# Reordered output products in the halved feed-forward, with the P1 partial carried into P2's PSUM bank

A Trainium2 kernel in Tile, reviewed for correctness before it was run.

## The reference

~~~python
import jax, jax.numpy as jnp
from jax import lax
import numpy as np
D_MODEL = 1024
BATCH = 1
SEQ = 512
DEPTH = 2
HEAD_DIM = 64
CONV_CH = 256
CONV_WIDTH = 3
HGRN_HEADS = 4
HGRN_DK = 64
HGRN_DV = 64
HGRN_QK = HGRN_HEADS * HGRN_DK
HGRN_WIDTH = HGRN_HEADS * HGRN_DV
CHUNK = 64
FOX_HEADS = 8
FOX_WIDTH = FOX_HEADS * HEAD_DIM
Q_BLOCK = 128
MIX_WIDTH = CONV_CH + HGRN_WIDTH + FOX_WIDTH
MIX_IN_SIZES = (CONV_CH, CONV_CH, CONV_CH,
                HGRN_QK, HGRN_QK, HGRN_WIDTH, HGRN_WIDTH,
                FOX_WIDTH, FOX_WIDTH, FOX_WIDTH, FOX_HEADS)
MIX_IN = sum(MIX_IN_SIZES)
D_FF = 2816
EPS = 1e-6
MASK_VALUE = -1e30
kernel_name = "hybrid_parallel_conv_hgrn2_fox_macaron"
def rms_norm(x, gain):
    xf = x.astype(jnp.float32)
    inv = lax.rsqrt(jnp.mean(xf * xf, axis=-1, keepdims=True) + EPS)
    return (xf * inv).astype(x.dtype) * gain
def swiglu(h, w_in, w_out):
    gate, up = jnp.split(h @ w_in, 2, axis=-1)
    return (jax.nn.silu(gate) * up) @ w_out
def short_conv_mixer(x_in, b_gate, c_gate, conv_w):
    u = c_gate * x_in
    taps = conv_w[:, None, :].astype(u.dtype)
    y = lax.conv_general_dilated(u, taps, window_strides=(1,),
                                 padding=((CONV_WIDTH - 1, 0),),
                                 dimension_numbers=('NWC', 'WIO', 'NWC'),
                                 feature_group_count=CONV_CH)
    return b_gate * y
def hgrn2_mixer(q, f_logit, v, g, lb, out_gain):
    f32 = jnp.float32
    bsz, seqlen, _ = q.shape
    n_chunks = seqlen // CHUNK
    z = f_logit.astype(f32)
    lb = lb.astype(f32)
    log_f = jax.nn.log_sigmoid(z) + jnp.log1p(lb * jnp.exp(-z))
    k = (1.0 - lb) * jax.nn.sigmoid(-z)
    def to_chunks(t, d):
        return t.astype(f32).reshape(bsz, n_chunks, CHUNK, HGRN_HEADS, d).transpose(1, 0, 3, 2, 4)
    qc, kc, lfc = to_chunks(q, HGRN_DK), to_chunks(k, HGRN_DK), to_chunks(log_f, HGRN_DK)
    vc = to_chunks(v, HGRN_DV)
    causal = jnp.tril(jnp.ones((CHUNK, CHUNK), dtype=bool))[:, :, None]
    def step(state, inp):
        qb, kb, vb, lfb = inp
        bcum = jnp.cumsum(lfb, axis=-2)
        rel = bcum[..., :, None, :] - bcum[..., None, :, :]
        decay = jnp.where(causal, jnp.exp(jnp.where(causal, rel, 0.0)), 0.0)
        scores = jnp.einsum('bhtd,bhsd,bhtsd->bhts', qb, kb, decay)
        o = (jnp.einsum('bhts,bhsv->bhtv', scores, vb)
             + jnp.einsum('bhtd,bhdv->bhtv', qb * jnp.exp(bcum), state))
        b_last = bcum[..., -1:, :]
        state = (jnp.exp(b_last[..., 0, :])[..., None] * state
                 + jnp.einsum('bhsd,bhsv->bhdv', kb * jnp.exp(b_last - bcum), vb))
        return state, o
    s0 = jnp.zeros((bsz, HGRN_HEADS, HGRN_DK, HGRN_DV), f32)
    _, o = lax.scan(step, s0, (qc, kc, vc, lfc))
    o = o.transpose(1, 0, 3, 2, 4).reshape(bsz, seqlen, HGRN_HEADS, HGRN_DV)
    gate = g.astype(f32).reshape(bsz, seqlen, HGRN_HEADS, HGRN_DV)
    o = rms_norm(o, out_gain) * jax.nn.silu(gate)
    return o.reshape(bsz, seqlen, HGRN_WIDTH).astype(q.dtype)
def fox_mixer(q, k, v, f_logit, f_bias, q_gain, k_gain):
    f32 = jnp.float32
    bsz, seqlen, _ = q.shape
    def heads(t):
        return t.reshape(bsz, seqlen, FOX_HEADS, HEAD_DIM).transpose(0, 2, 1, 3)
    qh = rms_norm(heads(q), q_gain) * (HEAD_DIM ** -0.5)
    kh = rms_norm(heads(k), k_gain)
    vh = heads(v)
    log_f = jax.nn.log_sigmoid((f_logit + f_bias).astype(f32))
    cum = jnp.cumsum(log_f, axis=1).transpose(0, 2, 1)
    kpos = jnp.arange(seqlen)
    def block(i):
        start = i * Q_BLOCK
        qb = lax.dynamic_slice_in_dim(qh, start, Q_BLOCK, axis=2)
        cb = lax.dynamic_slice_in_dim(cum, start, Q_BLOCK, axis=2)
        qpos = start + jnp.arange(Q_BLOCK)
        s = (jnp.einsum('bhqd,bhkd->bhqk', qb, kh).astype(f32)
             + (cb[..., :, None] - cum[..., None, :]))
        s = jnp.where(qpos[:, None] >= kpos[None, :], s, MASK_VALUE)
        p = jax.nn.softmax(s, axis=-1)
        return jnp.einsum('bhqk,bhkd->bhqd', p.astype(vh.dtype), vh)
    o = lax.map(block, jnp.arange(seqlen // Q_BLOCK))
    return o.transpose(1, 0, 3, 2, 4).reshape(bsz, seqlen, FOX_WIDTH)
def setup_inputs(seed: int = 0) -> dict:
    key = jax.random.key(seed)
    ks = jax.random.split(key, 17)
    nrm = jax.random.normal
    f32 = jnp.float32
    return {
        "x": nrm(ks[0], (BATCH, SEQ, D_MODEL), f32),
        "ffn1_norm": 1.0 + 0.02 * nrm(ks[1], (DEPTH, D_MODEL), f32),
        "ffn1_w_in": nrm(ks[2], (DEPTH, D_MODEL, 2 * D_FF), f32) * D_MODEL ** -0.5,
        "ffn1_w_out": nrm(ks[3], (DEPTH, D_FF, D_MODEL), f32) * D_FF ** -0.5,
        "mix_norm": 1.0 + 0.02 * nrm(ks[4], (DEPTH, D_MODEL), f32),
        "w_mix_in": nrm(ks[5], (DEPTH, D_MODEL, MIX_IN), f32) * D_MODEL ** -0.5,
        "conv_w": nrm(ks[6], (DEPTH, CONV_WIDTH, CONV_CH), f32) * CONV_WIDTH ** -0.5,
        "hgrn_lb_logits": nrm(ks[7], (DEPTH, HGRN_QK), f32),
        "hgrn_out_gain": 1.0 + 0.02 * nrm(ks[8], (DEPTH, HGRN_DV), f32),
        "fox_q_gain": 1.0 + 0.02 * nrm(ks[9], (DEPTH, HEAD_DIM), f32),
        "fox_k_gain": 1.0 + 0.02 * nrm(ks[10], (DEPTH, HEAD_DIM), f32),
        "fox_f_bias": 2.0 + 0.5 * nrm(ks[11], (DEPTH, FOX_HEADS), f32),
        "w_mix_out": nrm(ks[12], (DEPTH, MIX_WIDTH, D_MODEL), f32) * MIX_WIDTH ** -0.5,
        "ffn2_norm": 1.0 + 0.02 * nrm(ks[13], (DEPTH, D_MODEL), f32),
        "ffn2_w_in": nrm(ks[14], (DEPTH, D_MODEL, 2 * D_FF), f32) * D_MODEL ** -0.5,
        "ffn2_w_out": nrm(ks[15], (DEPTH, D_FF, D_MODEL), f32) * D_FF ** -0.5,
    }
def reference(x, ffn1_norm, ffn1_w_in, ffn1_w_out, mix_norm, w_mix_in, conv_w,
              hgrn_lb_logits, hgrn_out_gain, fox_q_gain, fox_k_gain, fox_f_bias,
              w_mix_out, ffn2_norm, ffn2_w_in, ffn2_w_out):
    lb_soft = jax.nn.softmax(hgrn_lb_logits.astype(jnp.float32), axis=0)
    lower_bounds = jnp.clip(jnp.cumsum(lb_soft, axis=0) - lb_soft[0:1], 0.0, 1.0)
    split_at = [int(s) for s in np.cumsum(MIX_IN_SIZES)[:-1]]
    for l in range(DEPTH):
        x = x + 0.5 * swiglu(rms_norm(x, ffn1_norm[l]), ffn1_w_in[l], ffn1_w_out[l])
        h = rms_norm(x, mix_norm[l]) @ w_mix_in[l]
        (c_x, c_b, c_c, h_q, h_f, h_i, h_g, f_q, f_k, f_v, f_f) = jnp.split(h, split_at, axis=-1)
        y = jnp.concatenate([
            short_conv_mixer(c_x, c_b, c_c, conv_w[l]),
            hgrn2_mixer(h_q, h_f, h_i, h_g, lower_bounds[l], hgrn_out_gain[l]),
            fox_mixer(f_q, f_k, f_v, f_f, fox_f_bias[l], fox_q_gain[l], fox_k_gain[l]),
        ], axis=-1)
        x = x + y @ w_mix_out[l]
        x = x + 0.5 * swiglu(rms_norm(x, ffn2_norm[l]), ffn2_w_in[l], ffn2_w_out[l])
    return x
_drawn_inputs = setup_inputs
def setup_inputs(seed=0):
    import zlib
    import numpy as np
    out = dict(_drawn_inputs(seed))
    spreads = {}
    factors = {'ffn1_norm': 3.086,
     'hgrn_out_gain': 6.995,
     'fox_q_gain': 8.0,
     'fox_k_gain': 8.0,
     'ffn2_norm': 5.439}
    for name, (base, spread) in spreads.items():
        noise = np.random.default_rng([zlib.crc32(name.encode()), seed]).standard_normal(out[name].shape)
        drawn = base * np.exp(spread * noise) if base else spread * noise
        out[name] = __import__('jax').numpy.asarray(drawn.astype(out[name].dtype))
    for name, factor in factors.items():
        out[name] = (out[name] * factor).astype(out[name].dtype)
    return out
~~~

## The kernel before

This version passed the check below.

Parts that the change does not touch are left out, as marked.

~~~python
from contextlib import ExitStack
from functools import partial
import concourse.bass as bass
import concourse.tile as tile
from concourse import mybir
from concourse._compat import with_exitstack
from concourse.masks import make_identity
F32 = mybir.dt.float32
F32R = mybir.dt.float32r
BF16 = mybir.dt.bfloat16
U8 = mybir.dt.uint8
I32 = mybir.dt.int32
AF = mybir.ActivationFunctionType
ALU = mybir.AluOpType
AX = mybir.AxisListType
LNEXP = "natural_log_exp_and_others"
SILU = "silu_and_others"
NOSYNC = mybir.DependencyInfo(mybir.DependencyClass.NoSync, mybir.DependencyReason.DATA)
BANKS = {"mm": 3, "sc": 2, "pt": 2, "po": 1}
LOOK, LAG = 3, 1
P = 128
T = 512
D = 1024
DEPTH = 2
KD = D // P
FF = 2816
NFF = FF // P
CHUNKS = ((0, 8), (8, 8), (16, 6))
ORDER_IN = ("P1", "P2", "P6", "P5", "P7", "P3", "P4")
ORDER_OUT = ("P2", "P1", "P5", "P6", "P7", "P3", "P4")
LEAD = 3
AHEAD_LOAD, AHEAD_SUM = 4, 4
FIRST = 6
SKEW_HELD, SKEW_MOVING = 16, 48
PARTED = (10, 16)
PAIRS = (1, 5)
EPS = 1e-6
CH = 64
NCH = T // CH
HD = 64
NH = 8
C_X, C_B, C_C, H_Q, H_F, H_I, H_G = (256 * i for i in range(7))
F_Q, F_K, F_V, F_F = 1792, 2304, 2816, 3328
NEGATIVE = ("P1", "P7", "P4")
SUM = {
    "P2": (1, 0), "P1": (0, 0), "P5": (0, 0), "P6": (0, 0), "P7": (0, 1), "P3": (1, 1), "P4": (0, 0),
}
def plan(covered):
    into = lambda c: [
        ("I", f, p) for f in range(max(covered, c[0]), c[0] + c[1], 2) for p in ORDER_IN
    ]
    outof = lambda c: [("O", (c, g), p) for p in ORDER_OUT for g in range(2)]
    seq = into(CHUNKS[0])
    for c, pattern in ((0, "IIIIO" + "IIO" * 11 + "IOIO"), (1, "IIIIO" + "IOIIO" * 5 + "IOIOO")):
        ii, oo = iter(into(CHUNKS[c + 1])), iter(outof(c))
        seq += [next(ii if k == "I" else oo) for k in pattern]
        assert next(ii, None) is None and next(oo, None) is None
    at = {s: n for n, s in enumerate(seq)}
    N = len(seq)
    todo, lives, loose = {n: [] for n in range(-1, N)}, [], []
# ... lines 61 to 64 left out
    load = [
        1024 + (
            512 if kind == "O" else {"P2": 512, "P7": 512, "P3": 512}.get(p, 0) if p != "P4"
            else 1024 if w < CHUNKS[2][0] else 2048
        )
        for kind, w, p in seq
    ]
    for u in dict.fromkeys((k, w) for k, w, _ in seq):
        kind, w = u
        split = {p: at[kind, w, p] - LEAD for p in ORDER_IN}
        begin = {0: split["P1"] - AHEAD_LOAD, 1: split["P2"] - AHEAD_LOAD, 3: split["P4"] - AHEAD_LOAD}
        if kind == "I":
            end = {0: "P7", 1: "P3", 2: "P5", 3: "P4"}
            m = split["P6"] - 1
            if w == covered:
                when(-1, 6, "adds", u)
                when(0, 2, "total", u, "S3")
                continue
            else:
                begin[2] = m - 1 - AHEAD_SUM - AHEAD_LOAD
                begin[3] = split["P7"] - 2 - AHEAD_LOAD
                when(m - 1 - AHEAD_SUM, 5, "add", u, 2, 3)
                between(m - 1, m, "total", u, "S2")
                when(max(m, split["P2"]), 6, "adds", u)
                between(max(m, split["P1"]) + 1, split["P7"] - 1, "total", u, "S3")
        else:
            end = {0: "P7", 1: "P2", 2: "P3", 3: "P4"}
            begin[2] = split["P5"] - AHEAD_SUM - AHEAD_LOAD
            when(split["P5"] - AHEAD_SUM, 5, "add", u, 2, 3)
            if w[0]:
                when(split["P5"] + 1, 5, "add", u, 2, 0)
            else:
                between(split["P5"] + 1, split["P5"] + 2, "total", u, "S2")
            when(split["P5"] + 3, 5, "add", u, 0, 2)
            when(split["P6"] + 1, 5, "add", u, 2, 1)
        for q in range(4):
            lives.append((begin[q], split[end[q]], u, q))
    free = {t: -99 + t for t in range(8)}
    for b, e, u, q in sorted(lives, key=lambda x: x[0]):
        t = min(free, key=free.get)
        assert free[t] <= max(b, 0) + 2, (u, q, b, free)
        b, free[t] = max(b, free[t]) if free[t] >= 0 else b, e
        when(b, 4 if b >= 0 else b - 99, "load", u, q, t)
    for c in range(2):
        n0 = {p: at["O", (c, 0), p] for p in ORDER_OUT}
        last = at["I", CHUNKS[c + 1][0] + (4, 2)[c], "P4"] - 1
        place = {}
        for i, p in enumerate(ORDER_OUT):
            a = at["O", (c, 1), ORDER_OUT[i - 2]] if i > 1 else n0["P2"] - 3
            loose.append((a, min(n0[p] - 3, last if p == "P7" else N), ("moving", c, p)))
        between(n0["P1"], n0["P5"] - 4, "hidden", c, (0, 0), (0, 1))
        between(n0["P5"], n0["P6"] - 4, "hidden", c, (0, 0), (1, 1))
        between(n0["P6"] - 4, min(n0["P7"] - 4, last - 1), "hidden", c, (0, 1), (1, 1))
        between(n0["P6"] - 3, min(n0["P4"] - 4, last), "hidden", c, (0, 0), (1, 0))
    done = {}
    for a, b, what in sorted(loose, key=lambda x: (x[1], x[0])):
        key = what[1] if what[0] in ("moving", "hidden") else None
        a = max(a, done.get(key, 0)) if key is not None else a
        n = min(range(a, max(a, b) + 1), key=lambda n: (load[n], n))
        assert n <= max(b, 0), (a, b, what)
        load[n] += 1024
        if key is not None:
            done[key] = n
        when(n, 3, *what)
# ... lines 129 to 131 left out
class Trunk:
    def __init__(self, ctx, tc):
# ... lines 134 to 137 left out
        self.const = ctx.enter_context(tc.tile_pool(name="const", bufs=1))
        self.res = ctx.enter_context(tc.tile_pool(name="res", bufs=1))
        self.wp = ctx.enter_context(tc.tile_pool(name="wp", bufs=1))
        self.ps = ctx.enter_context(
            tc.tile_pool(name="ps", bufs=1, space=bass.MemoryType.PSUM)
        )
        self.ident = self.const.tile([P, P], F32, tag="ident", name="ident")
        make_identity(nc, self.ident)
        self.ones_mean = self.const.tile([P, P], F32R, tag="ones_mean", name="ones_mean")
        nc.vector.memset(self.ones_mean.bitcast(F32), 1.0 / D)
        self.epsc = self.const.tile([P, 1], F32, tag="epsc", name="epsc")
        nc.vector.memset(self.epsc, EPS)
        self.xT = self.res.tile([P, KD, T], F32, tag="xT", name="xT")
# ... lines 151 to 156 left out
    def build_consts(self, scratch):
        nc = self.nc
        c = self.const
        self.ones_blk = c.tile([P, P], F32R, tag="ones_blk", name="ones_blk")
# ... lines 161 to 164 left out
        self.ones_c = c.tile([P, 1], F32, tag="ones_c", name="ones_c")
        nc.vector.memset(self.ones_c, 1.0)
        self.ident2 = c.tile([P, CH], F32, tag="ident2", name="ident2")
# ... lines 168 to 170 left out
        self.smask = c.tile([P, T], F32, tag="smask", name="smask")
        nc.vector.memset(self.smask, 1.0)
        nc.vector.memset(self.smask.rearrange("p (c t) -> p c t", t=CH)[:, :, 0:1], 0.0)
        self.utri = c.tile([P, T], F32R, tag="utri", name="utri")
        self.maskb = c.tile([P, P], BF16, tag="maskb", name="maskb")
        self.lmask = c.tile([P, 6, CH], U8, tag="lmask", name="lmask")
# ... lines 177 to 200 left out
        for l in range(1, 7):
            b = both[l % 2]
            i = nc.vector.tensor_scalar(b, y, scalar1=float(2**l), scalar2=None, op0=ALU.is_lt)
            self.tc.add_manual_dep(i.ins, self.first_low, NOSYNC, reason="given order")
# ... lines 205 to 211 left out
    def bank(self, tag):
        return self.ps.tile([P, T], F32, tag=tag, name=self.n(tag), bufs=BANKS[tag])
# ... lines 214 to 216 left out
    def table(self, name):
# ... lines 218 to 220 left out
        p = self.nc.scalar.preload_act_table_set(name)
        if not self.tab_users:
            self.follow("a", p)
        for user in self.tab_users:
            self.tc.add_manual_dep(p.ins, user, NOSYNC, reason="table order")
        self.tab_users = []
        self.tab = p.ins.name
    def act(self, out, in_, func, **kw):
        i = self.nc.scalar.activation(out, in_, func, **kw)
        if self.tab is not None:
            self.tc.add_manual_dep(i.ins, self.tab, NOSYNC, reason="table order")
        self.tab_users.append(i.ins.name)
        return i
    def follow(self, engine, i):
        if engine in self.chain:
            self.tc.add_manual_dep(i.ins, self.chain[engine], NOSYNC, reason="given order")
        self.chain[engine] = i.ins.name
    def granule(self, parts, kk, ahead=True, skew=0, keep=False, queued=False, first=False):
        nc = self.nc
        c = sum(ap.shape[1] for ap in parts)
        st = self.wp.tile([P, 1024], F32, tag="st", name=self.n("st"), bufs=2)
        s3 = st[:, : kk * c].rearrange("p (k c) -> p k c", k=kk)
        at = 0
        for ap in parts:
            w = ap.shape[1]
            d = nc.sync.dma_start(s3[:, :, at : at + w], ap.rearrange("(k p) c -> p k c", p=P))
            if queued:
                self.follow("s", d)
            at += w
        with self.tc.high_priority() if ahead and not keep else ExitStack():
            hi, lo = self.parted(st[:, : kk * c], 1 if ahead else kk, skew, keep or first)
        h3, l3 = (a.rearrange("p (k c) -> p k c", k=kk) for a in (hi, lo))
        return [(h3[:, i, :], l3[:, i, :]) for i in range(kk)]
    def parted(self, src, pieces=1, skew=0, keep=False):
        nc = self.nc
        n = src.shape[1]
        hl = self.wp.tile([P, 2 * 1024 + 64], F32R, tag="hl", name=self.n("hl"), bufs=3)
        hh, ll = (hl[:, a + skew : a + skew + n] for a in (0, 1024))
        w = n // pieces
        for c in range(0, n, w):
            hi, lo = hh[:, c : c + w], ll[:, c : c + w]
            a = nc.scalar.copy(hi, src[:, c : c + w])
            b = nc.vector.tensor_sub(lo, src[:, c : c + w], hi)
            if pieces > 1 or keep:
                self.follow("a", a)
                self.follow("v", b)
        return hh, ll
    def mm3(self, acc, ah, al, bh, bl, first, last, parted=False, keep=False, lows=False):
        nc = self.nc
        n = bh.shape[-1]
# ... lines 271 to 273 left out
        for c in (slice(0, n // 2), slice(n // 2, n)) if parted else (slice(0, n),):
            i = nc.tensor.matmul(
                acc[:, c], ah, bh[:, c], start=first and c.start == 0, stop=False,
                skip_group_check=True,
            )
# ... lines 279 to 281 left out
        (a, b), (c, d) = rest[::-1] if lows else rest
        nc.tensor.matmul(acc, a, b, start=False, stop=False, skip_group_check=True)
        i = nc.tensor.matmul(acc, c, d, start=False, stop=last, skip_group_check=True)
        if keep:
            self.follow("p", i)
# ... lines 287 to 289 left out
    def stream_steps(self, jobs, parts_of, act, nk, mid=None, pre=None, given=None, queued=False, ending=None, calm=False):
        k = 0
        while k < nk:
            kk = min(2, nk - k)
            if callable(mid) and k == nk - 2:
                mid()
            if pre is not None:
                pre(k)
            end = k + kk == nk
            if end and ending is not None:
                jobs = ending
            skew = SKEW_MOVING if jobs[0][2] is not None and jobs[-1][0].shape[-1] < T else 0
            keep = given is not None and given(k)
            rows = self.granule(
                parts_of(k, kk), kk, pre is None and not (calm and k == 0), skew, keep,
                queued, queued and k == 0,
            )
# ... lines 307 to 312 left out
            )
            for n, ((acc, cols, toks, *more), j) in enumerate(order):
                if pre is not None and n == len(order) // 2:
                    pre(k, True)
                if isinstance(mid, tuple) and (k, len(order) // 2) == (mid[0], n):
                    mid[1]()
                ah, al = act(k + j)
                hi, lo = rows[j]
                first, last = k + j == 0 and not more, end and j == kk - 1
                if toks is None:
                    self.mm3(acc, hi[:, cols], lo[:, cols], ah, al, first, last)
                else:
                    self.mm3(acc, ah[:, toks], al[:, toks], hi[:, cols], lo[:, cols], first, last)
            k += kk
            yield
    def xact(self, k):
        return self.xh[k], self.xl[k]
    def begin_norm(self, gain_ap):
        nc = self.nc
        self.gain = self.const.tile([P, KD], F32, tag="gain", name=self.n("gain"), bufs=2)
# ... lines 333 to 343 left out
    def scaled(self, j, xj, keep):
        nc = self.nc
        x2 = self.res.tile([P, 2, T], F32R, tag=f"x{j}", name=self.n("x2"))
# ... lines 347 to 355 left out
    def squared(self, j, xj, pool):
        nc = self.nc
        if j == 0:
            self.sqacc = self.res.tile([P, T], F32, tag="sqa", name=self.n("sqa"))
            nc.scalar.activation(self.sqacc, xj, AF.Square)
        else:
            sq = pool.tile([P, T], F32, tag=self.tt, name=self.n("sq"), bufs=self.tb)
            nc.scalar.activation(sq, xj, AF.Square)
            nc.vector.tensor_add(self.sqacc, self.sqacc, sq)
    def rsqrt(self, out, v, r, t, keep=False):
        nc = self.nc
        A, V = ((lambda i, e=e: self.follow(e, i)) if keep else (lambda i: i) for e in "av")
# ... lines 368 to 371 left out
    def parted_norm(self, pool, tags, bufs, keep=False):
        nc = self.nc
        hi, lo = (pool.tile([P, T], F32R, tag=tag, name=self.n("sh"), bufs=bufs) for tag in tags)
        a, b = nc.scalar.copy(hi, self.sqacc), nc.vector.tensor_sub(lo, self.sqacc, hi)
        if keep:
            self.follow("a", a)
            self.follow("v", b)
        return hi, lo
    def end_norm(self, bank, pool, parts, keep=False):
# ... lines 381 to 383 left out
        r = pool.tile([P, T], F32, tag=self.tt, name=self.n("nr"), bufs=self.tb)
        t = pool.tile([P, T], F32, tag=self.tt, name=self.n("nt"), bufs=self.tb)
        self.table(LNEXP)
        A = (lambda i: self.follow("a", i)) if keep else (lambda i: i)
        A(self.act(r, bank, AF.Ln, bias=self.epsc))
        A(self.act(r, r, AF.Exp, scale=-0.5))
        self.inv = self.res.tile([P, T], F32, tag="inv", name=self.n("inv"))
        self.rsqrt(self.inv, bank, r, t, keep)
    def ffn(self, w_in, w_out, next_gain, covered, begin=None, out=None):
        nc = self.nc
        tc = self.tc
        with tc.tile_pool(name=self.n("ffn"), bufs=1) as fp:
            self.tt, self.tb = "g2", 2
            if begin is not None:
                x, gain, logits = begin
            self.hq = {}
            self.entry = {}
            self.final = out is not None
            halved = self.halved(fp, w_in, w_out, covered)
            if begin is None:
# ... lines 404 to 413 left out
            f0, nf = CHUNKS[-1]
            if next_gain is not None:
                self.begin_norm(next_gain)
            self.ntog += 1
            if out is not None:
                self.way_out(w_out, out, f0, nf)
                return
            for dg in range(2):
# ... lines 422 to 429 left out
                for i in range(4):
# ... lines 431 to 435 left out
                    )
                    if next_gain is not None:
                        self.norm_part(j, fp)
    def cover(self, fp, w_in, covered, begin, then):
        nc = self.nc
        x, gain, logits = begin
        for f in range(0, covered, 2):
# ... lines 443 to 456 left out
            if opening:
                nt = iter(["xh4", "xl4", "xh5", "xl5", "xh6", "xl6", "r2", "r3", "r4", "r5"])
                consts = self.build_consts(
                    lambda dt: fp.tile([P, T], dt, tag=next(nt), name=self.n("c"))
# ... lines 461 to 464 left out
            if opening:
# ... lines 466 to 468 left out
                self.lower_bounds(logits, fp.tile([P, T], F32, tag="g1", name=self.n("lb"), bufs=2))
# ... lines 470 to 479 left out
            def values(i, cleared, f=f, keep=keep):
                self.values(fp, f, i, *cleared, keep)
            if not keep:
                for i in range(2):
                    values(i, clear(i))
        return clear, values
    def clear(self, fp, pg, pu, keep):
        nc = self.nc
        gi = fp.tile([P, T], F32, tag="g2", name=self.n("gi"), bufs=2)
        ui = fp.tile([P, T], F32, tag="u2", name=self.n("ui"), bufs=2)
        A, V = ((lambda i, e=e: self.follow(e, i)) if keep else (lambda i: i) for e in "av")
# ... lines 491 to 494 left out
    def values(self, fp, f, i, gi, ui, keep):
        V = (lambda i: self.follow("v", i)) if keep else (lambda i: i)
# ... lines 497 to 499 left out
    def enter(self, fp, w_in, then):
        nc = self.nc
        H = T // 2
        A, V = (lambda i, e=e: self.follow(e, i) for e in "av")
# ... lines 504 to 519 left out
        self.ngain = self.const.tile([P, KD], F32, tag="ngain", name=self.n("ngain"))
# ... lines 521 to 527 left out
        def quarter(a, b):
            X[a, b] = t = fp.tile([P, 4, H], F32, tag=f"r{2 + 2 * a + b}", name=self.n("xn"))
# ... lines 530 to 536 left out
        def high(name):
            c = ORDER_IN.index(name)
            src, other = X[SUM[name]], name in NEGATIVE
            hi, lo = (
                fp.tile([P, 4, H], F32R, tag=f"x{w}{c}", name=self.n("xc")) for w in "hl"
            )
            self.xc[name] = hi, lo
            A(nc.scalar.activation(hi, src, AF.Copy, scale=-1.0) if other else nc.scalar.copy(hi, src))
            def low():
                V(nc.vector.scalar_tensor_tensor(
# ... lines 547 to 563 left out
        quarter(0, 0)
        high("P1")
        quarter(1, 0)
        lows["P1"]()
        next(second)
        next(second)
        high("P2")
        quarter(0, 1)
        lows["P2"]()
        quarter(1, 1)
        next(second)
        next(second)
        add((0, 0), (0, 1))
        high("P5")
        clear(0, 0)
        lows["P5"]()
        next(second)
        next(second)
        next(second, None)
        add((0, 0), (1, 1))
        high("P6")
        self.given["total"]()
        lows["P6"]()
        self.given["prepare"](0)
        self.given["prepare"](1)
# ... lines 589 to 592 left out
        self.entry = {
            0: lambda: both("P7"),
            1: lambda: (both("P3"), add((0, 0), (1, 0))),
            3: lambda: high("P4"),
            7: lambda: values(0, 1),
            9: lambda: clear(2, 0),
            10: lambda: values(2, 0),
            13: lambda: values(2, 1),
        }
        self.between = {4: lambda: lows["P4"](), 13: lambda: clear(2, 1)}
    def quarter(self, fp, c, a, b):
        if (c, a, b) not in self.hq:
            self.hq[c, a, b] = fp.tile(
# ... lines 606 to 614 left out
    def halves_of_x(self, fp):
        nc = self.nc
        H = T // 2
        self.ngain = self.const.tile([P, KD], F32, tag="ngain", name=self.n("ngain"))
        nc.scalar.activation(self.ngain, self.gain, AF.Copy, scale=-1.0)
        X = {}
        for a, b in ((0, 0), (1, 0), (1, 1), (0, 1)):
            X[a, b] = t = fp.tile([P, 4, H], F32, tag=f"r{2 + 2 * a + b}", name=self.n("xn"))
# ... lines 623 to 632 left out
        def part(name):
            c = ORDER_IN.index(name)
            src = q(*SUM[name])
            hi, lo = (
                fp.tile([P, 4, H], F32R, tag=f"x{w}{c}", name=self.n("xc")) for w in "hl"
            )
            self.two(hi, lo, src, name in NEGATIVE)
            self.xc[name] = hi, lo
        yield part("P1")
        add((0, 0), (0, 1))
        yield part("P2")
        yield part("P3")
        yield part("P5")
        add((0, 0), (1, 1))
        add((0, 1), (1, 1))
        yield part("P6")
        add((0, 0), (1, 0))
        yield part("P7")
        yield part("P4")
    def two(self, hi, lo, src, other):
        nc = self.nc
        if other:
# ... lines 655 to 659 left out
            )
        return nc.scalar.copy(hi, src), nc.vector.tensor_sub(lo, src, hi)
    def halved(self, fp, w_in, w_out, covered):
        nc = self.nc
        H = T // 2
        seq, steps = plan(covered)
        A, V, G, S = (lambda i, e=e: self.follow(e, i) for e in "avgs")
        raw, sums, parts, mov = {}, {}, {}, {}
        def src(u, q):
            kind, w = u
            if kind == "I":
                r, c, v = (q % 2) * 512, (q // 2) * FF + w * P, w_in
            else:
                r, c, v = (CHUNKS[w[0]][0] + 4 * (q % 2)) * P, (q // 2) * 512 + w[1] * 256, w_out
            return v[r : r + 512, c : c + 2 * P].rearrange("(k p) c -> p k c", p=P)
        def load(u, q, tag):
            raw[u, q] = t = self.res.tile([P, 4, 2 * P], F32, tag=f"x{tag}", name=self.n("w"))
# ... lines 677 to 679 left out
        def total(u, name):
            q = lambda i: raw[u, i]
            if name == "S2" and u[0] == "I":
                sums[u] = fp.tile([P, 4, 2 * P], F32, tag="S", name=self.n("S"), bufs=2)
# ... lines 684 to 690 left out
        def prepare(kind, w, p):
            u = kind, w
            t = {
                "P1": lambda: raw[u, 0], "P2": lambda: raw[u, 1], "P5": lambda: raw[u, 2],
                "P6": lambda: sums[u] if kind == "I" else raw[u, 2], "P7": lambda: raw[u, 0],
                "P3": lambda: raw[u, 1] if kind == "I" else raw[u, 2], "P4": lambda: raw[u, 3],
            }[p]()
            src = t.rearrange("p k c -> p (k c)")
            hl = self.wp.tile([P, 2 * 1024 + 64], F32R, tag="hl", name=self.n("hl"), bufs=3)
            hi, lo = (hl[:, a + SKEW_HELD : a + SKEW_HELD + 1024] for a in (0, 1024))
            A(nc.scalar.copy(hi, src))
            parts[u, p] = [a.rearrange("p (k c) -> p k c", k=4) for a in (hi, lo)]
            return lambda: V(nc.vector.tensor_sub(lo, src, hi))
        def moving(c, p):
            hi, lo = (
                fp.tile([P, 4, H], F32R, tag=f"m{w}", name=self.n("m"), bufs=2) for w in "hl"
# ... lines 707 to 719 left out
        def product(u, p, bank, start, stop, parted):
            hi, lo = parts.pop((u, p))
            xh, xl = self.xc[p] if u[0] == "I" else mov[u[1][0], p]
            for i in range(2):
                acc, c = bank[:, i * H : (i + 1) * H], slice(i * P, (i + 1) * P)
                for k in range(4):
                    self.mm3(
                        acc, hi[:, k, c], lo[:, k, c], xh[:, k, :], xl[:, k, :],
                        start and i == 0 and k == 0, stop and i == 1 and k == 3,
                        parted and i == 0 and k == 0, True,
                        u == ("I", covered) and p == "P4" and bool(self.entry),
                    )
        tmp = lambda tag: fp.tile([P, T], F32, tag=tag, name=self.n(tag), bufs=2)
# ... lines 733 to 740 left out
        for q in (2, 0, 3, 1):
            raw[u, q] = t = fp.tile(
# ... lines 743 to 755 left out
        yield
        prepare(*seq[LEAD - 1])()
        ring = {"I": (self.ntog + 1) % 2, "O": self.ntog % 2}
        used = {"I": 0, "O": 0}
        work, rounded = {}, []
        def bank(kind):
            used[kind] += 1
            return self.bank(names[ring[kind]][(used[kind] - 1) % 4])
        for n, (kind, w, p) in enumerate(seq):
            u = kind, w
            new = ("P1", "P2", "P5")
            k = {"P2": "c", "P5": "b", "P3": "b"}.get(p, "a")
            if p in new:
                work[u, k] = bank(kind)
            acc = work[u, k]
            product(
                u, p, acc, p in new, p in ("P2", "P3", "P4"),
                kind == "I" and p == "P1" and w in (covered, *PARTED),
            )
            if u == ("I", covered) and p == "P6":
                work[u, "g2"] = g2 = tmp("g2")
                A(nc.scalar.activation(g2, acc, AF.Copy, scale=-1.0))
            rest = prepare(*seq[n + LEAD]) if n + LEAD < len(seq) else None
            if kind == "O":
                c, g = w
                for r, b, f in {
                    "P2": ((0, 0, -0.5),), "P1": ((0, 0, -0.5),), "P5": ((1, 1, -0.5),),
                    "P6": ((0, 1, -0.5),), "P7": ((1, 1, 0.5),), "P3": ((0, 1, 0.5),),
                    "P4": ((1, 0, 0.5),),
                }[p]:
                    xs = self.xT[:, 4 * r + 2 * g : 4 * r + 2 * g + 2, b * H : (b + 1) * H]
                    V(nc.vector.scalar_tensor_tensor(
                        out=xs, in0=pair(acc), scalar=f, in1=xs, op0=ALU.mult, op1=ALU.add
                    ))
            elif p == "P1":
                work[u, "g1"] = g1 = tmp("g1")
                A(nc.scalar.activation(g1, acc, AF.Copy, scale=-1.0))
            elif p == "P2":
                g1 = work[u, "g1"]
                V(nc.vector.tensor_sub(g1, g1, acc))
                A(self.act(g1, g1, AF.Silu))
            elif p == "P6" and (u, "g2") in work:
                pass
            elif p == "P6":
                work[u, "g2"] = g2 = tmp("g2")
                A(nc.scalar.activation(g2, acc, AF.Copy, scale=-1.0))
            elif p == "P5":
                work[u, "u2"] = u2 = tmp("u2")
                A(nc.scalar.activation(u2, acc, AF.Copy, scale=-1.0))
            elif p == "P7":
                u2 = work[u, "u2"]
                V(nc.vector.tensor_add(u2, u2, acc))
            elif p == "P3":
                g2 = work[u, "g2"]
                V(nc.vector.tensor_add(g2, g2, acc))
                A(self.act(g2, g2, AF.Silu))
            else:
                g1, g2, u2 = (work[u, x] for x in ("g1", "g2", "u2"))
                c = next(i for i, (f0, nf) in enumerate(CHUNKS) if f0 <= w < f0 + nf)
                if c < 2:
                    a, k = divmod(w - CHUNKS[c][0], 4)
                    for b, g, v in ((1, g2, u2), (0, g1, acc)):
                        V(self.hidden(
                            self.quarter(fp, c, a, b)[:, k : k + 2, :], pair(g), pair(v), a != b
                        ))
                else:
                    q = (w - CHUNKS[c][0]) // 2
                    y = fp.tile([P, 2, T], F32, tag="S", name=self.n("y"), bufs=2)
                    for c, g, v in ((slice(H, T), g2, u2), (slice(0, H), g1, acc)):
                        if self.final:
                            V(nc.vector.scalar_tensor_tensor(
# ... lines 827 to 831 left out
                    hh, hl = (
                        fp.tile([P, 2, T], F32R, tag=f"r{t}", name=self.n("hh")) for t in tags[q]
# ... lines 834 to 836 left out
            if n in self.between:
                self.between.pop(n)()
            if rest is not None:
                rest()
            if kind == "I" and p == "P4" and w >= CHUNKS[2][0]:
                final = w + 2 == CHUNKS[2][0] + CHUNKS[2][1]
                rounded.append((n if final else n + 4, y, hh, hl))
            if rounded and n >= rounded[0][0] and (kind == "O" or rounded[0][0] == n):
                _, y, hh, hl = rounded.pop(0)
                A(nc.scalar.copy(hh, y))
                V(nc.vector.tensor_sub(hl, y, hh))
            run(n)
# ... lines 849 to 851 left out
    def lower_bounds(self, logits, scratch):
# ... lines 853 to 877 left out
        self.lb = self.const.tile([P, DEPTH, 2], F32, tag="lb", name="lb")
        self.lb1 = self.const.tile([P, DEPTH, 2], F32, tag="lb1", name="lb1")
# ... lines 880 to 902 left out
    def mix(self, l, w, w_out, conv_w, out_gain, q_gain, k_gain, f_bias, next_gain):
        nc, tc = self.nc, self.tc
        FM2 = [slice(0, P), slice(P, 2 * P)]
        TOK = [slice(c, c + P) for c in (0, 128, 256, 384)]
        with tc.tile_pool(name=self.n("mix"), bufs=1) as mp:
            col = lambda name, n: mp.tile([P, n], F32, tag=name, name=self.n(name))
            pair = lambda p, tag, dt=F32: [
                p.tile([P, T], dt, tag=f"{tag}{i}", name=self.n(tag)) for i in range(2)
# ... lines 911 to 914 left out
            self.zmask = mp.tile([P, T], BF16, tag="zm", name=self.n("zm"))
# ... lines 916 to 944 left out
            def tokens(a, banks=("mm", "mm")):
                bs = [self.bank(t) for t in banks]
                jobs = []
                for i in range(4):
                    acc = bs[i // 2][:, 256 * (i % 2) : 256 * (i % 2) + 256]
                    jobs.append((acc, slice(0, 256), TOK[i]) + ((False,) if i % 2 else ()))
                yield from self.stream_steps(jobs, cols((a, 256)), self.xact, KD)
                return bs
            left, right = ExitStack(), ExitStack()
            hp = left.enter_context(tc.tile_pool(name=self.n("hg"), bufs=1))
            hb = right.enter_context(tc.tile_pool(name=self.n("hb"), bufs=1, side="right"))
# ... lines 956 to 962 left out
            z, q = (hp.tile([P, 2, T], F32, tag=t, name=self.n(t)) for t in ("z", "q"))
            sg = hb.tile([P, 2, T], F32, tag="sg", name=self.n("sg"))
# ... lines 965 to 971 left out
            ib = hp.tile([P, 4, P], F32, tag="t", name=self.n("ib"), bufs=self.tb)
# ... lines 973 to 990 left out
            v = hp.tile([P, 4, 264], F32, tag="v", name=self.n("v"))
            zf = mp.tile([P, 4, NH], F32, tag="zf", name=self.n("zf"))
# ... lines 993 to 1007 left out
            for part, n in enumerate(hgrn):
                if n is None:
                    break
                if n == 0:
                    left.close()
                    ap1 = left.enter_context(
                        tc.tile_pool(name=self.n("at"), bufs=1, reuse_waits="tile")
                    )
                    for tag in ("PH", "PL"):
                        ap1.tile([P, 4, 2, P], F32R, tag=tag, name=self.n(tag), bufs=2)
# ... lines 1018 to 1034 left out
            def finish():
# ... lines 1036 to 1039 left out
                ap2 = right.enter_context(
                    tc.tile_pool(name=self.n("fy"), bufs=1, side="right", reuse_waits="tile")
# ... lines 1042 to 1044 left out
            def conv():
                for i in range(2):
# ... lines 1047 to 1049 left out
                    if i == 0:
                        inv2 = ap2.tile([P, T], F32, tag="t", name=self.n("iv2"), bufs=self.tb)
# ... lines 1052 to 1056 left out
            def beside(attend, dense, first=0, then=()):
                for _ in range(first):
                    next(dense, None)
                for n, _ in enumerate(attend, first):
                    if n == 1:
                        for copy in self.later:
                            copy()
                        self.later = []
                    if n == 3 and then:
# ... lines 1066 to 1106 left out
    def conv_in(self, pool, i, px, pc, inv2, cw):
        nc = self.nc
        u = pool.tile([P, T], F32, tag="t", name=self.n("cu"), bufs=self.tb)
        y = self.mp.tile([P, T], F32, tag=f"cyl{i}", name=self.n("cy"))
        nc.scalar.copy(y, px)
        nc.vector.tensor_mul(u, pc, inv2)
        nc.vector.tensor_mul(u, u, y)
# ... lines 1114 to 1123 left out
    def conv_out(self, pool, i, pb):
        nc = self.nc
        y = self.cy[i]
        u = pool.tile([P, T], F32, tag="t", name=self.n("cu"), bufs=self.tb)
        nc.vector.tensor_mul(u, pb, self.inv)
        nc.vector.tensor_mul(u, y, u)
        self.yl[i] = self.mp.tile([P, T], F32R, tag=f"cyl{i}", name=self.n("cyl"))
        nc.scalar.copy(self.yh[i], u)
        nc.vector.tensor_sub(self.yl[i], u, self.yh[i])
    def hgrn(self, l, hp, hb, z, q, v, sg, og):
        nc = self.nc
        W = 2 * T
        own = lambda tag, shape: hp.tile(shape, F32, tag=tag, name=self.n(tag))
        tmp = lambda: hb.tile([P, W], F32, tag="T", name=self.n("T"), bufs=4)
# ... lines 1138 to 1143 left out
        C = lambda a: a.rearrange("p (c t) -> p c t", t=CH)
# ... lines 1145 to 1174 left out
        for r in range(2):
            tb = self.bank("pt")
            for i in range(4):
                nc.tensor.transpose(
                    tb[:, i * P : (i + 1) * P], span(kd, r)[:, i * P : (i + 1) * P], self.ident
                )
            nc.scalar.copy(span(kt, r), tb)
        dc, qe = own("dc", [P, 2 * NCH]), own("z", [P, W])
        self.act(dc, C(b)[:, :, CH - 1], AF.Exp)
# ... lines 1184 to 1186 left out
        yield 2
        def scores(bank, at, held, moving, n):
            for x in range(8):
                for hh, par in quarters:
                    c = 2 * x + par
                    nc.tensor.matmul(
                        bank[hh][rows[par], at + x * n : at + (x + 1) * n],
                        held[rows[hh], c * CH : (c + 1) * CH], moving(rows[hh], c),
                        start=True, stop=True,
                    )
        A = own("A", [P, 2, 8, CH])
# ... lines 1198 to 1259 left out
        for group, then in (((2,), 4), ((3, 4), 4), ((5,), 3), ((6,), 2)):
            sb = [self.bank("pt" if group[0] != 3 else "sc") for _ in range(2)]
            made = []
            for at, lev in enumerate(group):
                w = 2**lev // 2
                e, e2 = tmp(), hp.tile([P, T], F32, tag=self.tt, name=self.n("e2"), bufs=self.tb)
# ... lines 1266 to 1313 left out
        hi, lo = (hb.tile([P, W], F32R, tag="T", name=self.n("T"), bufs=4) for _ in range(2))
# ... lines 1315 to 1341 left out
        y = self.mp.tile([P, 2, 2, T], F32R, tag="hy", name=self.n("hy"))
# ... lines 1343 to 1348 left out
    def fox_decay(self, mp, zf):
        nc = self.nc
        a = mp.tile([P, 4, NH], F32, tag="fa", name=self.n("fa"))
        lf = mp.tile([P, 4, NH], F32, tag="fl", name=self.n("fl"))
# ... lines 1353 to 1356 left out
        lh = mp.tile([P, 4, NH], F32R, tag="flh", name=self.n("flh"))
        ll = mp.tile([P, 4, NH], F32R, tag="fll", name=self.n("fll"))
# ... lines 1359 to 1368 left out
        self.negc = mp.tile([NH, 2, T], F32R, tag="negc", name=self.n("negc"))
# ... lines 1370 to 1374 left out
    def fox_qkv(self, mp, hf, tokens, half):
        nc = self.nc
        qk = mp.tile([P, 4, 4, 2, HD], F32, tag="qk", name=self.n("qk"), bufs=2)
        for w, a in enumerate((F_Q, F_K)):
            banks = yield from tokens(a + 256 * hf, ("mm", "mm" if w == hf else "po"))
            s16 = lambda tag: mp.tile([P, 4, 4], F32, tag=tag, name=self.n(tag), bufs=2)
# ... lines 1381 to 1398 left out
        V = mp.tile([P, 4, 4, 2, HD], F32R, tag="V", name=self.n("V"), bufs=2)
        def copy(i, bank):
            src = bank[:, 256 * (i % 2) : 256 * (i % 2) + 256].rearrange("p (h d) -> p h d", d=HD)
            sc = self.invc[:, i : i + 1]
# ... lines 1403 to 1414 left out
    def fox_prep(self, pool, h, qk, g, tag="pt", second=None):
        nc = self.nc
        tl = lambda p, tag: pool.tile([p, T], F32R, tag=tag, name=self.n(tag), bufs=2)
        QA, KA, KB = tl(P, "QA"), tl(P, "KA"), tl(66, "KB")
        QB = self.qb[h % 2][:66, :]
# ... lines 1420 to 1449 left out
    def fox_attend(self, pool, hf, half, g, ops, made=None):
        nc = self.nc
        V = half[hf][1]
        tl = lambda tag, n: pool.tile([P, T], F32, tag=tag, name=self.n(tag), bufs=n)
        def scores(ops, i):
            QA, QB, KA, KB = ops
# ... lines 1456 to 1459 left out
            s1 = lambda tag: pool.tile([P, 1], F32, tag=tag, name=self.n(tag), bufs=3)
# ... lines 1461 to 1502 left out
        for n, (h, i) in enumerate(items):
# ... lines 1504 to 1514 left out
            if i % 2 == 0:
                PH, PL = (
                    pool.tile([P, 4, 2, P], F32R, tag=t_, name=self.n(t_), bufs=2)
# ... lines 1518 to 1537 left out
    def way_out(self, w_out, out, f0, nf):
        nc = self.nc
        for dg in range(2):
# ... lines 1541 to 1559 left out
            for n, (bk, c, t, _) in enumerate(last):
                o = self.res.tile([P, T], F32, tag=f"x{(4 * dg + n) % 8}", name=self.n("xo"))
# ... lines 1562 to 1569 left out
    def open_stream(self, x, gain, fp, parts, jobs, consts):
        nc = self.nc
        A, V, E, C = (lambda i, e=e: self.follow(e, i) for e in "avps")
        held, xb = {}, {}
        def load(j):
            xs = fp.tile([P, T], F32, tag=f"x{'hl'[j % 2]}{j // 2}", name=self.n("xs"))
# ... lines 1576 to 1584 left out
        def weights(k):
            st = self.wp.tile([P, 1024], F32, tag="st", name=self.n("st"), bufs=2)
# ... lines 1587 to 1596 left out
            hl = self.wp.tile([P, 2 * 1024 + 64], F32R, tag="hl", name=self.n("hl"), bufs=3)
            return s3, hl
        def part(s3, hl, j, first=False):
            hi, lo = (hl[:, a + 512 * j : a + 512 * j + 512] for a in (0, 1024))
            if first:
                i = nc.vector.tensor_copy(hi, s3[:, j, :])
                self.tc.add_manual_dep(i.ins, self.tables, NOSYNC, reason="given order")
# ... lines 1604 to 1612 left out
        rows = fp.tile([P, T], F32, tag="u2", name=self.n("gr"), bufs=2)[:KD, :P]
        zeros = fp.tile([P, T], F32, tag="u2", name=self.n("z"), bufs=2)[:, :P]
# ... lines 1615 to 1617 left out
        self.gain = self.const.tile([P, KD], F32, tag="gain", name=self.n("gain"), bufs=2)
# ... lines 1619 to 1699 left out
_INS = [
# ... lines 1701 to 1704 left out
def kernel(**inputs):
# ... lines 1706 to 1710 left out
    for name in _INS:
        a = np.ascontiguousarray(inputs[name])
        arrays[f"in_{name}_dram"] = a
        args.append(
            nc.dram_tensor(
# ... lines 1716 to 1718 left out
    out = nc.dram_tensor("out_0_dram", (1, T, D), F32, kind="ExternalOutput").ap()
# ... lines 1720 to 1724 left out
~~~

## The change

The output side of the seven-product feed-forward now runs P1 before P2. After P1, ScalarE copies the partial product into a second PSUM bank, and P2 accumulates on top of it there, so that bank holds P1 + P2. The upper-left quarter of `xT` then needs one VectorE update per unit instead of two. The schedule in `plan` derives its first moving operand from `ORDER_OUT[0]`, so it follows the new order.

~~~diff
--- before.py
+++ after.py
@@ -26,9 +26,9 @@
 FF = 2816
 NFF = FF // P
 CHUNKS = ((0, 8), (8, 8), (16, 6))
 ORDER_IN = ("P1", "P2", "P6", "P5", "P7", "P3", "P4")
-ORDER_OUT = ("P2", "P1", "P5", "P6", "P7", "P3", "P4")
+ORDER_OUT = ("P1", "P2", "P5", "P6", "P7", "P3", "P4")
 LEAD = 3
 AHEAD_LOAD, AHEAD_SUM = 4, 4
 FIRST = 6
 SKEW_HELD, SKEW_MOVING = 16, 48
@@ -109,9 +109,9 @@
         n0 = {p: at["O", (c, 0), p] for p in ORDER_OUT}
         last = at["I", CHUNKS[c + 1][0] + (4, 2)[c], "P4"] - 1
         place = {}
         for i, p in enumerate(ORDER_OUT):
-            a = at["O", (c, 1), ORDER_OUT[i - 2]] if i > 1 else n0["P2"] - 3
+            a = at["O", (c, 1), ORDER_OUT[i - 2]] if i > 1 else n0[ORDER_OUT[0]] - 3
             loose.append((a, min(n0[p] - 3, last if p == "P7" else N), ("moving", c, p)))
         between(n0["P1"], n0["P5"] - 4, "hidden", c, (0, 0), (0, 1))
         between(n0["P5"], n0["P6"] - 4, "hidden", c, (0, 0), (1, 1))
         between(n0["P6"] - 4, min(n0["P7"] - 4, last - 1), "hidden", c, (0, 1), (1, 1))
@@ -764,23 +764,26 @@
         for n, (kind, w, p) in enumerate(seq):
             u = kind, w
             new = ("P1", "P2", "P5")
             k = {"P2": "c", "P5": "b", "P3": "b"}.get(p, "a")
-            if p in new:
+            if p in new and (u, k) not in work:
                 work[u, k] = bank(kind)
             acc = work[u, k]
             product(
-                u, p, acc, p in new, p in ("P2", "P3", "P4"),
+                u, p, acc, p in new and not (kind == "O" and p == "P2"), p in ("P2", "P3", "P4"),
                 kind == "I" and p == "P1" and w in (covered, *PARTED),
             )
             if u == ("I", covered) and p == "P6":
                 work[u, "g2"] = g2 = tmp("g2")
                 A(nc.scalar.activation(g2, acc, AF.Copy, scale=-1.0))
             rest = prepare(*seq[n + LEAD]) if n + LEAD < len(seq) else None
             if kind == "O":
                 c, g = w
+                if p == "P1":
+                    work[u, "c"] = bank(kind)
+                    A(nc.scalar.copy(work[u, "c"], acc))
                 for r, b, f in {
-                    "P2": ((0, 0, -0.5),), "P1": ((0, 0, -0.5),), "P5": ((1, 1, -0.5),),
+                    "P2": ((0, 0, -0.5),), "P1": (), "P5": ((1, 1, -0.5),),
                     "P6": ((0, 1, -0.5),), "P7": ((1, 1, 0.5),), "P3": ((0, 1, 0.5),),
                     "P4": ((1, 0, 0.5),),
                 }[p]:
                     xs = self.xT[:, 4 * r + 2 * g : 4 * r + 2 * g + 2, b * H : (b + 1) * H]
~~~

## The check

The check is the build for the chip, then a run in the instruction-level simulator with its race detector on. The run must end, and the outputs must be finite and agree with the reference within bounds. The ways it can end:

A. it passes
B. a data race: two accesses to the same memory (SBUF, PSUM or DRAM) that nothing orders, a PSUM bank conflict among them
C. a semaphore race: a wait that different increments can meet, or an increment or clear that is not ordered with a wait and can change what the wait sees
D. deadlock or hang: instructions wait on each other for ever, whether the build finds the cycle, the simulator stops, or the run times out
E. NaN or inf turns up in an output or on the way
F. wrong values: finite, but they differ from the reference by more than the check allows
G. a read of memory that was never written or still holds another tile's data, or an access out of bounds
H. the build refuses the kernel: no space, an operand or instruction that the hardware rules do not allow, or a check of the builder such as low-precision accumulation
I. the chip stops the program with an error

## The review, before the run

**Algebra.** Before, quarter (0,0) received -0.5·P2 and -0.5·P1. Now `"P1": ()` skips the first update and bank c holds P1 + P2 when P2's update reads it. Bank a still gathers P1, P6, P7 and P4, and bank b gathers P5 and P3. The result is unchanged.

**Seeded accumulation.** P2 runs with `start` false on a bank that ScalarE filled. The Trainium skill's PSUM page says ScalarE writes leave the written-bits alone, so the add depends on an earlier matmul having set them. An earlier full `product` sets all 512 columns: its first half starts the bank and its second half overwrites and sets. Before the first output unit, the bits depend on earlier users of the bank in code not shown. This is a risk of wrong values, but only if the build succeeds.

**Plan, raw weights.** For c = 0, positions are counted from the first item of the pattern. The output products sit at P1 4/7, P2 10/13, P5 16/19, P6 22/25, P7 28/31, P3 34/37 and P4 39/41. Raw quarter 0 of g = 0 now lives [-3,25] and quarter 1 lives [3,7]. Running the eight-slot allocation by hand, the tightest entry is g = 1 quarter 2: it begins at 8 and takes a slot free at 10, just inside `free[t] <= max(b, 0) + 2`. The c = 1 pattern also passes.

**Plan, moving operands.** P1 is placed at 1, P2 in [1,7], the first hidden add in [4,12] and P5 in [7,13]. `done` keeps them monotone, so the add to (0,0) follows P1's read. The `m` tiles have two buffers, and each is requested only after its predecessor's g = 1 product. Safe.

**Ordering.** The copy reads bank a after P1 and before P6 writes it, and P2 follows the copy. Tile tracks all of these accesses. No race is visible.

**PSUM banks, the doubtful place.** `outof` interleaves g inside each p, so both units are in flight together on a ring of four names, n0 to n3, taken by `(used[kind] - 1) % 4`.

- Old request order: c0=n0, c1=n1, a0=n2, a1=n3, b0=n0, b1=n1. P5 reuses exactly the names whose c banks have just retired, so any name list works.
- New request order: a0=n0, c0=n1, a1=n2, c1=n3, b0=n0, b1=n1. The extra `bank(kind)` call inside the P1 branch alternates a and c.

When P5 runs, the retired banks carry names n1 and n3, but the requests are n0 and n1. Both can be served only if n0 and n3 are the same tag. In the c = 1 chunk the ring starts two places later, and the condition becomes n1 = n2.

Slots belong to tags: `BANKS = {"mm": 3, "sc": 2, "pt": 2, "po": 1}`. A ring that meets both conditions needs every tag an even number of times. With eight banks split into two rings of four, the ring that holds the single `po` cannot meet them. `ntog` alternates which ring serves "O", so both rings are used.

The name list itself is not shown. With a natural list such as mm, mm, mm, po, the tiles a0, c0 and a1 hold mm and c1 holds po. Then b0 takes c0's slot, and b1 asks for mm while a0, a1 and b0 hold all three. The free slot is po. With sc, sc, pt, pt, b1 asks for sc while a0 and b0 hold both.

a0 is released only after P4 of g = 0 is read, and b0 only after P3. Both come after P5 of g = 1 in the PE chain: `product` passes `keep` as True, so `self.follow("p", i)` fixes the order. P5 of g = 1 therefore waits for a bank whose release waits for P5 of g = 1. Nothing breaks that cycle, and the scheduler would find it at build.

**Least trust:** `work[u, "c"] = bank(kind)` in the P1 branch, against the ring of tags.

A 5%, B 1%, C 1%, D 84%, E 1%, F 5%, G 1%, H 2%, I 0%
Forecast: D

## The result

The version deadlocked.

~~~text
DeadlockException: Deadlock detected!
Tile gain_1291_10057 (needed by I-10058, InstDMACopy from kernel.py::333) is waiting for a slot of tag 'gain' of pool 'const' (bufs=2); all of that tag's slots are held by gain_368_3455, gain_630_5444.
Tile st_377_3519 (needed by I-3520, InstDMACopy from kernel.py::246) is waiting for a slot of tag 'st' of pool 'wp' (bufs=2); all of that tag's slots are held by st_373_3461, st_375_3490.
Tile w_222_1732 (needed by I-1733, InstDMACopy from kernel.py::677) is waiting for a slot of tag 'x5' of pool 'res' (bufs=1); all of that tag's slots are held by w_195_1412.
Tile sc_213_1635 (needed by I-1636, InstMatmult from kernel.py::275) is waiting for a slot of tag 'sc' of pool 'ps' (bufs=2); all of that tag's slots are held by sc_172_1160, sc_207_1541.
Tile hl_214_1660 (needed by I-1661, InstTensorCopy from kernel.py::701) is waiting for a slot of tag 'hl' of pool 'wp' (bufs=3); all of that tag's slots are held by hl_208_1566, hl_209_1596, hl_211_1628.
If the tiles on a line above must be live at the same time, raise bufs= for their tag or give some of them another tag.
  line 1723, in kernel: with tile.TileContext(nc) as tc:
~~~

## The repair

A later version passed the same check. Against the failing version:

~~~diff
--- before.py
+++ after.py
@@ -759,33 +759,36 @@
         used = {"I": 0, "O": 0}
         work, rounded = {}, []
         def bank(kind):
             used[kind] += 1
             return self.bank(names[ring[kind]][(used[kind] - 1) % 4])
         for n, (kind, w, p) in enumerate(seq):
             u = kind, w
             new = ("P1", "P2", "P5")
             k = {"P2": "c", "P5": "b", "P3": "b"}.get(p, "a")
+            if kind == "O" and p == "P1" and w[1] == 0:
+                for x in "ca":
+                    for g in range(2):
+                        work[("O", (w[0], g)), x] = bank(kind)
             if p in new and (u, k) not in work:
                 work[u, k] = bank(kind)
             acc = work[u, k]
             product(
                 u, p, acc, p in new and not (kind == "O" and p == "P2"), p in ("P2", "P3", "P4"),
                 kind == "I" and p == "P1" and w in (covered, *PARTED),
             )
             if u == ("I", covered) and p == "P6":
                 work[u, "g2"] = g2 = tmp("g2")
                 A(nc.scalar.activation(g2, acc, AF.Copy, scale=-1.0))
             rest = prepare(*seq[n + LEAD]) if n + LEAD < len(seq) else None
             if kind == "O":
                 c, g = w
                 if p == "P1":
-                    work[u, "c"] = bank(kind)
                     A(nc.scalar.copy(work[u, "c"], acc))
                 for r, b, f in {
                     "P2": ((0, 0, -0.5),), "P1": (), "P5": ((1, 1, -0.5),),
                     "P6": ((0, 1, -0.5),), "P7": ((1, 1, 0.5),), "P3": ((0, 1, 0.5),),
                     "P4": ((1, 0, 0.5),),
                 }[p]:
                     xs = self.xT[:, 4 * r + 2 * g : 4 * r + 2 * g + 2, b * H : (b + 1) * H]
                     V(nc.vector.scalar_tensor_tensor(
                         out=xs, in0=pair(acc), scalar=f, in1=xs, op0=ALU.mult, op1=ALU.add
~~~

## Which parts matter

Each of these was run through the same check:

- only the part of the repair at lines 768 to 768 (from `if p in new and (u, k) not in work:`) of the failing version: deadlocked, as before

## Why

**The fault.** In the failing version, the order in which output units request PSUM banks no longer matches the order in which those banks fall free. Two lines cause this: `work[u, "c"] = bank(kind)` inside the P1 branch, and the new `ORDER_OUT`, which requests the long-lived bank a first.

`outof` interleaves the two units g = 0 and g = 1, so call their banks a0, a1 and so on. With `names[ring[kind]][(used[kind] - 1) % 4]`, the requests in chunk 0 are:

- before the change: c0=n0, c1=n1, a0=n2, a1=n3, b0=n0, b1=n1;
- in the failing version: a0=n0, c0=n1, a1=n2, c1=n3, b0=n0, b1=n1.

Banks c retire after P2. Before the change, b0 and b1 reuse exactly the retired names n0 and n1. In the failing version the retired banks carry n1 and n3.

**Reading the message.** The waiter `sc_213_1635` is needed by a matmul at line 275, the first matmul of `mm3`. A product issues 2 × 4 × 3 = 24 matmuls, and the next `hl` is taken directly after it. The gaps from `sc_207_1541` to `hl_208_1566` and from `sc_213_1635` to `hl_214_1660` are both 25, so each bank was taken just before its product, not in the P1 branch.

Between these two banks lie `hl_208`, `hl_209` and `hl_211`, one per item of `seq`, so the banks belong to items three apart. In chunk 0's pattern, P5 of g = 0 and g = 1 stand at positions 16 and 19, counted from the pattern's start. That fits `sc_207` as b0 and `sc_213` as b1; an input unit's P2 and P5 can also stand three apart, but the input requests are unchanged. The older holder `sc_172` fits a0, taken at position 4. All of this fits a ring `sc, sc, pt, pt`. That list is in lines left out, so it is inferred.

In code order: a0 (P1, 4), b0 (P5, 16), b1 (P5, 19), then P3 of g = 0 at 34 and P4 of g = 0 at 39. b0 took the slot c0 had left. b1 waits for a0 or b0. a0 is released only after the read following P4 of g = 0, and b0 only after the read following P3 of g = 0. Those products follow b1's product in the PE chain, because `product` passes `keep` as `True` and `self.follow("p", i)` fixes the order. That closes the cycle.

The `hl` line follows from it. With `LEAD = 3`, `hl_208`, `hl_209` and `hl_211` feed items 19, 20 and 21: the product that needs b1 and the two behind it. The `gain`, `st` and `x5` lines look like work queued behind the stall; the evidence does not trace them.

**The repair.** The inserted loop over `"ca"` and g draws c0, c1, a0, a1 before P1 of g = 0. The names are again n0 to n3 in the old order, and b0 and b1 fall on the names of retired c banks. Requesting early holds nothing, because a slot is taken at the first write.

The deletion of `work[u, "c"] = bank(kind)` is needed too. The inserted loop alone deadlocked. By counting with the inferred ring, the requests become c0=n0, c1=n1, a0=n2, a1=n3. Two further c banks are then drawn on n0 and n1, and b0 asks for n2 while a0 and a1 hold both `pt` slots. The message of that run is not printed. The deletion alone was not run; the copy would then look up a key nobody had set.

Every changed line of the repair belongs to the cure, and it removes the cycle itself. The reversed order, the ScalarE copy and P2's accumulation onto it stay, and the later version passed with them.

## On a chip

No program reaches the chip, because the exception is raised at build, on leaving `with tile.TileContext(nc) as tc:`. The wait is real and not a quirk of the checker: by the code's PE order, the product that needs the bank precedes the products whose results free it, so hardware waiting in that order would stall for ever (not run).

## The review in hindsight

The review was right. The deciding step was listing the bank requests with their ring index, before and after, and asking whether b0 and b1 fall on names that have retired. Its sentence "With sc, sc, pt, pt, b1 asks for sc while a0 and b0 hold both" matches the `sc` line of the message as read above, and its positions 16 and 19 for P5 agree with the three `hl` tiles between the two banks.

It also avoided depending on the name list, which is left out: it derived the conditions n0 = n3 and n1 = n2 and used the single `po` to argue that, if the eight banks are split into two rings of four, one of them must fail. It then closed the cycle with the PE chain. The seeded accumulation, its second worry, was rightly made conditional on a build that succeeds; the repaired version keeps that accumulation and passed in the simulator, though it still depends on earlier matmuls having set the written-bits. No real flaw stands out.

## What to carry to other kernels

When buffers are dealt from a rotating list of tags, a change to the order or place of the requests can change which tag each buffer gets, even if the number of buffers stays the same. Write out the requests in code order with their tags and lifetimes, and check that each new request falls on a tag with a slot that is free, or that is freed by work which does not itself wait for the request. Where an engine's order is fixed, that work must not stand behind the waiter. In a repair, remove the old request when a new one is added: here the early requests alone still deadlocked.
